# A change to a kernel

A Trainium2 kernel in raw Bass. Each change is traced through the code before it is run; then its result is given, and at the end why.

## The inputs

From the reference program:

~~~python
D_MODEL = 1024
BATCH = 1
SEQ = 2048
DEPTH = 1
DEC_BATCH = 8
DEC_SEQ = 1
PAST_LEN = 512
PAGE_SIZE = 128
D_MIX = D_MODEL
C_CONV = D_MIX // 2
N_HEADS = 8
HEAD_DIM = (D_MIX - C_CONV) // N_HEADS
N_KV_HEADS = 2
GROUP = N_HEADS // N_KV_HEADS
CONV_W = 31
N_IDX_HEADS = 4
IDX_DIM = 64
TOPK_MAX = 256
N_META = 16
NUM_BUCKETS = 32
MAX_DISTANCE = 128
Q_BLOCK = 128
EPS = 1e-6
LN_EPS = 1e-5
PROJ_SIZES = (C_CONV, C_CONV, C_CONV,
              N_HEADS * HEAD_DIM, N_KV_HEADS * HEAD_DIM,
              N_KV_HEADS * HEAD_DIM, N_HEADS * HEAD_DIM,
              N_IDX_HEADS * IDX_DIM, IDX_DIM, N_IDX_HEADS)
PROJ_SPLITS = tuple(int(s) for s in np.cumsum(PROJ_SIZES)[:-1])
D_IN = int(sum(PROJ_SIZES))
kernel_name = "hymba_conformer_dsa_decode_step"
_drawn_inputs = setup_inputs
def setup_inputs(seed: int = 0) -> dict:
    key = jax.random.key(seed)
    ks = jax.random.split(key, 17)
    n_pages = PAST_LEN // PAGE_SIZE
    n_pool = (DEC_BATCH * n_pages * 5) // 4
    nrm = jax.random.normal
    page_table = jax.random.permutation(ks[6], n_pool)[:DEC_BATCH * n_pages].reshape(DEC_BATCH, n_pages).astype(jnp.int32)
    return {
        "x_prompt": nrm(ks[0], (BATCH, SEQ, D_MODEL), jnp.float32),
        "x_sample": nrm(ks[1], (DEC_BATCH, DEC_SEQ, D_MODEL), jnp.float32),
        "cache_k": nrm(ks[2], (DEPTH, n_pool, PAGE_SIZE, N_KV_HEADS, HEAD_DIM), jnp.float32),
        "cache_v": nrm(ks[3], (DEPTH, n_pool, PAGE_SIZE, N_KV_HEADS, HEAD_DIM), jnp.float32),
        "cache_idx_k": nrm(ks[4], (DEPTH, n_pool, PAGE_SIZE, IDX_DIM), jnp.float32),
        "state_conv": 0.5 * nrm(ks[5], (DEPTH, DEC_BATCH, CONV_W - 1, C_CONV), jnp.float32),
        "page_table": page_table,
        "meta_tokens": nrm(ks[7], (N_META, D_MODEL), jnp.float32),
        "rel_bias": 0.5 * nrm(ks[8], (NUM_BUCKETS, N_HEADS), jnp.float32),
        "norm_g": 1.0 + 0.05 * nrm(ks[9], (DEPTH, D_MODEL), jnp.float32),
        "w_in": nrm(ks[10], (DEPTH, D_MODEL, D_IN), jnp.float32) * D_MODEL ** -0.5,
        "conv_w": nrm(ks[11], (DEPTH, CONV_W, C_CONV), jnp.float32) * CONV_W ** -0.5,
        "conv_b": 0.02 * nrm(ks[12], (DEPTH, C_CONV), jnp.float32),
        "conv_ln_g": 1.0 + 0.05 * nrm(ks[13], (DEPTH, C_CONV), jnp.float32),
        "conv_ln_b": 0.02 * nrm(ks[14], (DEPTH, C_CONV), jnp.float32),
        "w_out": nrm(ks[15], (DEPTH, D_MIX, D_MODEL), jnp.float32) * D_MIX ** -0.5,
        "final_norm_g": 1.0 + 0.05 * nrm(ks[16], (D_MODEL,), jnp.float32),
    }
def setup_inputs(seed=0):
    import zlib
    import numpy as np
    out = dict(_drawn_inputs(seed))
    spreads = {}
    factors = {'rel_bias': 3.731, 'conv_b': 5.936, 'conv_ln_g': 3.434, 'conv_ln_b': 8.0}
    for name, (base, spread) in spreads.items():
        noise = np.random.default_rng([zlib.crc32(name.encode()), seed]).standard_normal(out[name].shape)
        drawn = base * np.exp(spread * noise) if base else spread * noise
        out[name] = __import__('jax').numpy.asarray(drawn.astype(out[name].dtype))
    for name, factor in factors.items():
        out[name] = (out[name] * factor).astype(out[name].dtype)
    return out
~~~

## The kernel

This version passes the check below. Parts that the changes do not touch are left out, as marked.

~~~python
import concourse.bass as bass
from concourse import mybir
from contextlib import ExitStack
import math
import numpy as np
f32 = mybir.dt.float32
f32r = mybir.dt.float32r
bf16 = mybir.dt.bfloat16
i32 = mybir.dt.int32
ALU = mybir.AluOpType
ACT = mybir.ActivationFunctionType
AX = mybir.AxisListType
D = 1024
KC = D // 128
SEQ, META = 2048, 16
LP = SEQ + META
P = 128
NT = -(-LP // P)
LAST = NT - 1
LREM = LP - LAST * P
SROW, NS = 32, 8
SCOL, SGRP = 4, 32
C = 512
CC = C // 128
NH, HD, NKV, GRP = 8, 64, 2, 4
# ... lines 26 to 33 left out
NAT = 2 * 128 + 64 + IH
NEG = -1.0e30
EPS, LN_EPS = 1e-6, 1e-5
HALF = 8
SLOTS = NT - HALF
HALVES = ([[14, 15, 16], [11, 12, 13], [8, 9, 10]], [[5, 6, 7], [2, 3, 4], [0, 1]])
# ... lines 40 to 66 left out
def constants():
# ... lines 68 to 73 left out
    for b in range(NS):
        at("e8")[b, srow(b):srow(b) + NH] = 1
        at("e4")[SROW + b, b * IH:(b + 1) * IH] = 1
        at("e8t")[srow(b):srow(b) + NH, b] = 1
    for x in range(BANDX):
        at("band")[t5_bucket(np.array(255 - x)), x] += 1
        at("band")[NBUCKET - 1, x] -= 1
    for s in range(LS):
        at("samp")[t5_bucket(np.array(PAST - s)), s] += 1
        at("samp")[NBUCKET - 1, s] -= 1
    at("iota")[:] = np.tile(np.arange(8), 3)
    at("kk")[:] = TOPK_P
    at("kk")[SROW:SROW + NS, LAST] = TOPK_S
    for r in range(128):
        at("flip")[r, r // WIN * WIN + WIN - 1 - r % WIN] = 1
        at("avg")[r, r % WIN::WIN] = 1.0 / C
    return c
def part(cst, name):
    a, n = CONST_COLS[name]
    return cst[:, a:a + n]
def tile_rows(i):
    if i == 0:
        return [(0, META, "meta", 0), (META, P - META, "x", 0)]
    if i == LAST:
        return [(0, LREM, "x", LAST * P - META), (SROW, NS, "sample", 0)]
    return [(0, P, "x", i * P - META)]
class Jobs:
    def __init__(self, jobs):
        self.jobs = jobs
# ... lines 103 to 108 stand in the diff
    return mem.uw[:, 0:NS * NPAGE * 128].rearrange("p (n d) -> p n d", d=128)
def load_weights(eng, t, mem, n):
    w3 = t.w_in[0].rearrange("(c p) n -> p c n", p=128)
    cols = chunk_columns(*CHUNKS[n // NCHUNK][n % NCHUNK])
    at = 0
    for a, k in cols:
        eng.dma_start(mem.wst[:, n % 2, :, at:at + k], w3[:, :, a:a + k]).then_inc(mem.w_ld[n % 2], 32 // len(cols))
        at += k
def page_no(eng, ptab, n, cache):
    return eng.value_load(ptab[0:1, n:n + 1], min_val=0, max_val=cache.shape[1] - 1)
def load_known_pages(eng, pages, numbers, cache, dst, pages_in):
    for n in pages:
        eng.dma_start(dst[:, n, :], cache[0, bass.ds(numbers[n], 1)].rearrange("o s n d -> (o s) (n d)")).then_inc(pages_in, 16)
def load_pages(eng, pages, ptab, cache, layout, dst, pages_in):
    for n in pages:
        v = page_no(eng, ptab, n, cache)
        eng.dma_start(dst[:, n, :], cache[0, bass.ds(v, 1)].rearrange(layout)).then_inc(pages_in, 16)
def project_norm_and_keys(nc, t, mem):
    jobs = [("xT", 0)]
    for i in range(NT):
        if i + 1 < NT:
            jobs.append(("xT", i + 1))
        if i == 2:
            jobs.append(("bias", 0))
        jobs.append(("nat", i))
        if i:
            jobs.append(("ikT", i - 1))
    jobs.append(("ikT", NT - 1))
    J = Jobs(jobs)
    with ExitStack() as ctx:
        sb = lambda n, s, d=f32: ctx.enter_context(nc.sbuf_tensor(n, s, d))
        sem = lambda n: ctx.enter_context(nc.semaphore(n))
        xst = sb("xst", [128, XS, D])
        xs = mem.relu_stage
        sq = mem.big[:, SCOLS:SCOLS + D]
        ssq = sb("ssq", [128, NT])
        ms = sb("ms", [128, NT])
        rstd = sb("rstd", [128, NT])
        mhalf = sb("mhalf", [128, 1])
        gb = mem.big[:, SCOLS + D:SCOLS + 2 * D]
        wn = sb("wn", [128, KC, NAT])
        wnh = mem.iqs[:, :, :].rearrange("p h t -> p (h t)")[:, 0:KC * NAT].rearrange("p (c n) -> p c n", n=NAT)
        wnl = sb("wnl", [128, KC, NAT], f32r)
        natst = sb("natst", [128, 2, 384])
        bcb = sb("bcb", [32, BANDX])
        relb = sb("relb", [32, NH])
        rrow = mem.rrow
        psum = ctx.enter_context(nc.psum_tensor("psum0", [128, 4, UNIT], f32))
        x_in = [sem(f"x_in{s}") for s in range(XS)]
        c_in, g_in, w_in_s = sem("c_in"), sem("g_in"), sem("w_in_s")
        bias_in, ln_in = sem("bias_in"), sem("ln_in")
        sq_done, rstd_done, xs_done, zeroed = sem("sq_done"), sem("rstd_done"), sem("xs_done"), sem("zeroed")
        pool_step, w_hi, w_lo = sem("pool_step"), sem("w_hi"), sem("w_lo")
# ... lines 162 to 168 stand in the diff
        ikp = index_pages(mem)
# ... lines 170 to 229 stand in the diff
                            sp.dma_start(dst[QA * q:QA * q + QA, :], src[0, P * q:P * q + P].rearrange("(g a) -> a g", a=QA),
                                         allow_slow_non_contiguous=True).then_inc(ln_in, 16)
# ... lines 232 to 251 stand in the diff
                pool.wait_ge(sq_done, i + 1)
# ... lines 253 to 258 stand in the diff
                x_arrived(act, i)
                if i:
                    act.wait_ge(sq_done, i)
# ... lines 262 to 272 stand in the diff
                    if i >= HALF:
# ... lines 274 to 279 stand in the diff
                    nc.scalar.activation(natst[:, i % 2, 0:256], u[:, 0:256], ACT.Copy)
                    nc.scalar.activation(natst[:, i % 2, 256:384].rearrange("p (a d) -> p a d", a=2),
                                         u[:, 256:320].unsqueeze(1).to_broadcast([128, 2, 64]), ACT.Copy).then_inc(nat_done, 1)
                    nc.scalar.activation(mem.iw[:, i], u[:, 320:324], ACT.Copy, scale=float(IH) ** -0.5).then_inc(act_job, 1)
                elif kind == "bias":
                    nc.scalar.activation(rrow[:, :], u[0:NH, 0:BANDX], ACT.Copy).then_inc(act_job, 1)
                else:
                    nc.scalar.activation(mem.ikh[:, i * P:(i + 1) * P], u[:, 0:128], ACT.Copy).then_inc(act_job, 1)
        @block.vector
        def _(dve):
            def scale(i):
                dve.wait_ge(rstd_done, i + 1)
                if i >= 2:
                    dve.wait_ge(pe_job, J.jobs.index(("xT", i - 2)) + 1)
                nc.vector.scalar_tensor_tensor(xs[:, i % 2, :], xst[:, i % XS, :], rstd[:, i:i + 1], gb[:, :], ALU.mult, ALU.mult)\
                  .then_inc(xs_done, 1)
            dve.wait_ge(g_in, 16)
            scale(0)
            for n, (kind, i) in enumerate(J.jobs):
                u = psum[:, n % 4]
                if kind == "xT":
                    if i + 1 < NT:
                        scale(i + 1)
                    dve.wait_ge(act_job, n + 1)
# ... lines 304 to 309 stand in the diff
                                            in1=mem.ikh[:, i * P:(i + 1) * P].bitcast(f32), op=ALU.subtract).then_inc(dve_job, 1)
        @block.tensor
        def _(pe):
            ident = part(mem.cst, "ident")
            for n, (kind, i) in enumerate(J.jobs):
                u = psum[:, n % 4]
                if n >= 4:
                    pe.wait_ge(act_job, n - 3)
                    if J.count(n - 3, ("xT", "ikT")):
                        pe.wait_ge(dve_job, J.count(n - 3, ("xT", "ikT")))
                if kind == "xT":
                    if n == 0:
                        pe.wait_ge(c_in, 16)
                    pe.wait_ge(xs_done, i + 1)
# ... lines 324 to 334 stand in the diff
                elif kind == "bias":
                    pe.wait_ge(bias_in, 32)
                    last = nc.tensor.matmul(u[0:NH, 0:BANDX], relb[:, :], bcb[:, :], start=True, stop=True)
                else:
                    pe.wait_ge(nat_done, i + 1)
                    last = nc.tensor.transpose(u[:, 0:128], natst[:, i % 2, 256:384], ident)
                last.then_inc(pe_job, 1)
INDEXER = [("iq", 0), ("iq", 1)]
OTHERS = [("q", j) for j in range(4)] + [(a, j) for j in range(4) for a in ("ub", "ua")] + \
        [(a, j) for a in ("gc", "ga") for j in range(4)]
IQ_AT = 3
CHUNKS = (INDEXER + OTHERS, OTHERS[:IQ_AT] + INDEXER + OTHERS[IQ_AT:])
NCHUNK = len(CHUNKS[0])
SCORE_AT = {(0, 0): 0, (0, 13): 1, (1, 6): 2}
GROUPS = [[16, 15, 14], [13, 12, 11, 10], [9, 8, 7, 6, 5, 4, 3, 2]]
GMAX = max(len(g) for g in GROUPS)
SCOLS = max(sum(width(i) for i in g) for g in GROUPS)
score_col = lambda g, k: sum(width(i) for i in GROUPS[g][:k])
selected = lambda g: sum(len(x) for x in GROUPS[:g])
SEARCH = 8
TINY = 2.0 ** -100
GATES = ("gc", "ga")
def chunk_columns(name, j):
    if name in ("q", "ga"):
        return [(OFF[name] + 64 * j, 64), (OFF[name] + 256 + 64 * j, 64)]
    return [(OFF[name] + 128 * j, 128)]
KEYS = [range(a, min(a + UNIT // P, NT)) for a in range(0, NT, UNIT // P)]
KEYS_AT = (1, 15)
ROWS_AT, PAGES_AT = (1, 9), ((1, 17), (1, 18), (1, 20), (1, 21))
def select_jobs():
    jobs, late = [], []
# ... lines 366 to 368 left out
    for h, blocks in enumerate(HALVES):
        for c, (name, j) in enumerate(CHUNKS[h]):
# ... lines 371 to 380 left out
            for b in range(len(blocks)):
# ... lines 382 to 386 left out
                if b == 0 and (h, c - 1) == KEYS_AT:
                    jobs.append(("kD", 2, 0))
                if not (name == "iq" and max(blocks[b]) < 2):
                    jobs.append(("proj", h, c, b))
                put_late()
                if name == "ua":
                    late.append(("uT", h, j, b))
    put_late()
    return jobs
def project_and_select(nc, t, mem):
    jobs = select_jobs()
# ... lines 398 to 406 left out
    with ExitStack() as ctx:
        sb = lambda n, s, d=f32: ctx.enter_context(nc.sbuf_tensor(n, s, d))
        sem = lambda n: ctx.enter_context(nc.semaphore(n))
        wst, w_ld = mem.wst, mem.w_ld
        wh = sb("wh", [128, 2, KC, P], f32r)
        wl = sb("wl", [128, 2, KC, P], f32r)
# ... lines 413 to 420 left out
        kn = mem.uw[:, 2 * KC * P:2 * KC * P + NT * P].rearrange("p (i n d) -> p i n d", n=NKV, d=HD)
# ... lines 422 to 429 left out
        we = sb("we", [SROW + NS, NS * IH])
        ws = sb("ws", [NS * IH, NS])
        sscore = run[0:SROW + NS, 0:LS]
# ... lines 433 to 444 left out
        ikp = index_pages(mem)
        ikTs = scores[0:64, SCOLS - NS * PAST:].rearrange("p (b s) -> p b s", b=NS)
        srelu = run[0:NS * IH, UNIT:UNIT + LS]
        x_ld = [sem(f"x_ld{s}") for s in range(HALF)]
        w_hi, w_lo = sem("w_hi1"), sem("w_lo1")
# ... lines 450 to 461 left out
        dmas = lambda kind: {"iq": 4, "q": 4, "ua": 0}.get(kind, 1)
# ... lines 463 to 466 left out
        def made(eng, m):
            if staged_jobs[m][1] in GATES:
                eng.wait_ge(staged, m + 1)
            else:
                eng.wait_ge(combined, sum(1 for s in staged_jobs[:m + 1] if s[1] not in GATES))
        ut_out = [sem(f"ut_out{s}") for s in range(2)]
        def slot_written(eng, m):
            eng.wait_ge(out_s[m % 2], 16 * sum(dmas(s[1]) for s in staged_jobs[m % 2:m + 1:2]))
        def slot_free(eng, m):
            _, kind, j, h, b = staged_jobs[m]
            if kind == "ua":
                eng.wait_ge(pe_job, ut_of[h, j, b][1] + 1)
            else:
                slot_written(eng, m)
        def slots(h, b):
            tiles = HALVES[h][b]
            return tiles[0] - (HALF if h == 0 else 0), len(tiles)
        def write_masks(eng, g):
            for k, i in enumerate(GROUPS[g]):
                eng.wait_ge(mask_ready, selected(g) + k + 1)
                eng.dma_start(t.d_mask[i, :, 0:width(i)], scores[:, score_col(g, k):].bitcast(bf16)[:, 0:width(i)])\
# ... lines 488 to 490 left out
        act_no = lambda n: n + 1 - sum(1 for s in staged_jobs if s[0] <= n)
        block = ctx.enter_context(nc.Block())
        @block.sync
        def _(sp):
            def load_w(n):
                sp.wait_ge(w_lo, n - 1)
                load_weights(sp, t, mem, n)
            def store_staged(m):
                job, kind, j, hh, b = staged_jobs[m]
                s0, k = slots(hh, b)
                cols = slice(s0 * P, (s0 + k) * P)
                tiles = HALVES[hh][b]
                tok = slice(tiles[0] * P, (tiles[-1] + 1) * P)
                s = m % 2
                if kind == "ua":
                    q, n_ut = ut_of[hh, j, b]
                    sp.wait_ge(act_job, act_no(n_ut))
                    sp.dma_start(t.d_un[2 * j:2 * j + 2, :, tiles[0] + 1:tiles[-1] + 2, :].rearrange("e p s c -> p e (s c)"),
# ... lines 509 to 511 left out
                if kind in ("iq", "q"):
                    if kind == "iq" and hh == 1 and j == 0 and b == 0:
                        sp.wait_ge(pe_job, max(x for x in score_jobs if jobs[x][1] in GROUPS[1]) + 1)
                    for part_no, src in enumerate((hst, lst)):
                        for side in range(2):
                            rows = slice(64 * side, 64 * side + 64)
                            to = slice(64 * part_no, 64 * part_no + 64)
                            if kind == "iq":
                                sp.dma_start(iqs[to, 2 * j + side, cols].bitcast(f32),
                                             src[rows, s, 0:k * P].bitcast(f32)).then_inc(out_s[s], 16)
                            else:
                                head = j + 4 * side
                                sp.dma_start(t.d_q[tiles[0]:tiles[-1] + 1, to, head, :].rearrange("i p t -> p i t"),
                                             src[rows, s, 0:k * P].bitcast(f32).rearrange("p (i t) -> p i t", t=P))\
                                  .then_inc(out_s[s], 16)
                else:
                    dst = {"gc": t.d_gc, "ga": t.d_ga}[kind]
# ... lines 529 to 541 left out
            for n, (h, c) in enumerate(uses):
                if (h, c) == ROWS_AT:
                    sp.wait_ge(added, len(score_jobs))
                    sp.dma_start(kn[:, 0:LAST].rearrange("p i n d -> p i (n d)"),
                                 t.nk_p[0, 0, 0:LAST * P].rearrange("(i p) n d -> p i (n d)", p=P)).then_inc(kn_in, 16)
                    sp.dma_start(kn[0:LREM, LAST].rearrange("p n d -> p (n d)"),
                                 t.nk_p[0, 0, LAST * P:LP].rearrange("p n d -> p (n d)")).then_inc(kn_in, 16)
                if (h, c) in PAGES_AT:
                    part_no = PAGES_AT.index((h, c))
                    if part_no == 0:
                        sp.wait_ge(pe_job, jobs.index(("kT", 2, 0)) + 1)
                    if part_no >= 2:
                        sp.wait_ge(w_lo, len(uses) + part_no - 3)
                    m = NS * NPAGE // 4
                    k = (2, 3, 0, 1)[part_no] * m
                    load_known_pages(sp, range(k, k + m), mem.numbers, t.cache_k, kpage, mem.pg_in)
                if 4 <= n + 2 < len(uses):
                    load_w(n + 2)
                for m, (job, kind, j, hh, b) in enumerate(staged_jobs):
# ... lines 561 to 571 left out
            for k in range(GMAX):
                sp.wait_ge(mask_out[k], 16 * sum(1 for g in GROUPS if k < len(g)))
        @block.gpsimd
        def _(pool):
            def low(n):
                pool.wait_ge(w_hi, n + 1)
                nc.gpsimd.tensor_tensor(out=wl[:, n % 2], in0=wst[:, n % 2], in1=wh[:, n % 2].bitcast(f32),
                                        op=ALU.subtract).then_inc(w_lo, 1)
# ... lines 580 to 584 left out
            own = slice(LAST * P + SROW, LAST * P + SROW + NS)
            nc.gpsimd.tensor_tensor(out=iks[:, :], in0=mem.ikh[0:64, own].bitcast(f32), in1=mem.ikl[0:64, own].bitcast(f32),
                                    op=ALU.add).then_inc(iks_done, 1)
            for n, job in enumerate(jobs):
# ... lines 589 to 593 left out
                _, kind, j, hh, b = staged_jobs[m]
                k = slots(hh, b)[1] * P
                s = m % 2
                if kind in GATES:
                    continue
                pool.wait_ge(staged, m + 1)
                if kind in ("iq", "q"):
                    nc.gpsimd.tensor_tensor(out=lst[:, s, 0:k], in0=fst[:, s, 0:k], in1=hst[:, s, 0:k].bitcast(f32),
                                            op=ALU.subtract).then_inc(combined, 1)
                elif kind == "ua":
# ... lines 604 to 608 left out
        def _(act):
            def high(n):
# ... lines 611 to 613 left out
                nc.scalar.activation(wh[:, n % 2], wst[:, n % 2], ACT.Copy).then_inc(w_hi, 1)
            high(0)
            high(1)
            nc.scalar.activation(negative[:, :], part(mem.cst, "ident"), ACT.Copy, scale=-1.0).then_inc(negative_done, 1)
            masks_at = {min(n for n, j in enumerate(jobs) if j[0] == "score" and j[1] in GROUPS[g]): g - 1 for g in range(1, len(GROUPS))}
            rows_at = {jobs.index(("proj", 0, NCHUNK - 1, b)): b for b in range(len(HALVES[0]))}
            bias_rows_at = first[0, 4]
            for n, job in enumerate(jobs):
# ... lines 622 to 629 left out
                if n in rows_at:
                    s0, k = slots(0, rows_at[n])
                    for i in range(min(s0 + k, HALF) - 1, s0 - 1, -1):
                        act.dma_start(mem.xh[:, i].rearrange("p c t -> p (c t)").bitcast(f32), t.d_xh[i]).then_inc(x_ld[i], 16)
                        act.dma_start(mem.xl[:, i].rearrange("p c t -> p (c t)").bitcast(f32), t.d_xl[i]).then_inc(x_ld[i], 16)
                u = psum[:, n % 4]
                if job[0] == "proj":
                    _, h, c, b = job
                    kind, j = CHUNKS[h][c]
                    k = slots(h, b)[1] * P
                    if kind == "ub":
# ... lines 641 to 649 left out
                    if kind in ("iq", "q"):
                        if h == 0 and b == 0:
                            cols = u[:, 2 * P + SROW:2 * P + SROW + NS]
                            act.wait_ge(zero_pad, 2)
                            if kind == "iq":
                                for side in range(2):
                                    nc.scalar.activation(iqpad[:, 2 * j + side::NS * IH + IH], cols[64 * side:64 * side + 64],
                                                         ACT.Copy, scale=0.125)
                            else:
                                for side in range(2):
                                    rows = slice(64 * side, 64 * side + 64)
                                    h = j + 4 * side
                                    nc.scalar.activation(qpad_rows[rows, :, h:h + SCOL * SGRP:SGRP], cols[rows].rearrange("p (r c) -> p r c", r=2),
                                                         ACT.Copy, scale=0.125).then_inc(qpad_done, 1)
                        nc.scalar.activation(fst[:, s, 0:k], u[:, 0:k], ACT.Copy, scale=0.125)
                        nc.scalar.activation(hst[:, s, 0:k], u[:, 0:k], ACT.Copy, scale=0.125).then_inc(staged, 1)
                    elif kind == "ua":
                        nc.scalar.activation(fst[:, s, 0:k], u[:, 0:k], ACT.Copy).then_inc(staged, 1)
# ... lines 668 to 674 left out
                elif job[0] == "uT":
# ... lines 676 to 681 left out
                    nc.scalar.activation(ut[:, q % 2, :, 0:k].rearrange("p e i c -> p i e c"),
                                         u[:, 0:k * P].rearrange("p (i e c) -> p i e c", e=2, c=CB), ACT.Copy).then_inc(act_job, 1)
                elif job[0] in ("kT", "kD"):
                    to = mem.kh if job[0] == "kT" else mem.kl
                    tok = slice(KEYS[job[1]][0] * P, width(KEYS[job[1]][-1]))
                    k = tok.stop - tok.start
                    if job[1] < 2:
                        nc.scalar.activation(to[:, job[2], tok], u[:, 0:k], ACT.Copy).then_inc(act_job, 1)
                    else:
                        nc.scalar.activation(to[:, :, tok], u[:, 0:NKV * k].rearrange("p (n t) -> p n t", t=k), ACT.Copy)\
                          .then_inc(act_job, 1)
                elif job[0] == "we":
                    nc.scalar.activation(ws[:, :], u[0:NS * IH, 0:NS], ACT.Copy).then_inc(act_job, 1)
                elif job[0] == "page":
                    nc.scalar.activation(ikTs[:, job[1]], u[0:64, 0:PAST], ACT.Copy).then_inc(act_job, 1)
                elif job[0] == "ss":
                    nc.scalar.activation(srelu, u[0:NS * IH, 0:LS], ACT.Relu).then_inc(act_job, 1)
                elif job[0] == "sw":
                    nc.scalar.activation(sscore[SROW:SROW + NS, :], u[SROW:SROW + NS, 0:LS], ACT.Copy).then_inc(act_job, 1)
            write_masks(act, len(GROUPS) - 1)
        @block.tensor
        def _(pe):
# ... lines 704 to 709 left out
            for n, job in enumerate(jobs):
# ... lines 711 to 713 left out
                if job[0] == "proj":
                    _, h, c, b = job
                    w = uses.index((h, c))
                    s0, k = slots(h, b)
                    if b == 0:
                        pe.wait_ge(w_lo, w + 1)
# ... lines 720 to 722 left out
                    for cc in range(KC):
                        for e, (a, x) in enumerate(((wh, mem.xh), (wh, mem.xl), (wl, mem.xh))):
                            last = nc.tensor.matmul(u[:, 0:k * P], a[:, w % 2, cc, :], x[:, s0:s0 + k, cc, :],
                                                    start=(cc == 0 and e == 0), stop=(cc == KC - 1 and e == 2))
# ... lines 727 to 741 left out
                elif job[0] == "kT":
                    pe.wait_ge(kn_in, 32)
                    tiles = KEYS[job[1]]
# ... lines 745 to 783 left out
        def _(dve):
# ... lines 785 to 795 left out
            for gno, tiles in enumerate(GROUPS):
# ... lines 797 to 805 left out
                for c, i in enumerate(tiles):
                    if gno:
                        for k, x in enumerate(GROUPS[gno - 1]):
                            if score_col(gno - 1, k) < score_col(gno, c + 1) and score_col(gno, c) < score_col(gno - 1, k + 1):
                                dve.wait_ge(mask_out[k], 16 * sum(1 for g in GROUPS[:gno] if k < len(g)))
# ... lines 811 to 865 left out
                def count(at, into):
                    for c, i in enumerate(tiles):
                        V.tensor_scalar(hit[:, 0:width(i)], sc[c], at[:, c:c + 1] if len(at.shape) == 2 else at[:, c], 0.0,
                                        ALU.is_ge, ALU.add, accum_out=into[:, c:c + 1])
                        dr()
# ... lines 871 to 989 left out
def attend_and_convolve(nc, t, mem):
# ... lines 991 to 1038 left out
    with ExitStack() as ctx:
        sb = lambda n, s, d=f32: ctx.enter_context(nc.sbuf_tensor(n, s, d))
        sem = lambda n: ctx.enter_context(nc.semaphore(n))
# ... lines 1042 to 1092 left out
        ptab = mem.ptab
# ... lines 1094 to 1133 left out
        def rows_read(eng, n):
            p = last_step(n)
            eng.wait_ge(nm_ready, units_before(p + 1))
        @block.sync
        def _(sp):
            sp.dma_start(qp[:, :, :].rearrange("p a b -> p (a b)"), t.d_qs).then_inc(s_in, 16)
            sp.dma_start(own[:, 0:128], t.nk_s[0, :, 0].rearrange("b n d -> b (n d)")).then_inc(s_in, 16)
            sp.dma_start(own[:, 128:256], t.nv_s[0, :, 0].rearrange("b n d -> b (n d)")).then_inc(s_in, 16)
            sp.dma_start(m16b[:, :], t.d_mask[LAST, SROW:SROW + NS, 0:LS]).then_inc(s_in, 16)
# ... lines 1143 to 1149 left out
            def load_tile(n):
# ... lines 1151 to 1154 left out
                if n == 0:
                    sp.wait_ge(q16_zero, 1)
                    for side in range(NKV):
                        at = slice(64 * side, 64 * side + 64)
                        sp.dma_start(q16[:, side, at].rearrange("p (h t) -> p h t", t=LREM).bitcast(f32),
                                     t.d_q[i, :, GRP * side:GRP * side + GRP, 0:LREM]).then_inc(q_in[s], 16)
                    for h in range(NH):
                        sp.dma_start(mask[h * LREM:(h + 1) * LREM, s, 0:LP], t.d_mask[i, 0:LREM, 0:LP]).then_inc(m_in[s], 16)
# ... lines 1163 to 1168 left out
            def load_windows(q):
# ... lines 1170 to 1175 left out
                for r in range(2):
# ... lines 1177 to 1179 left out
                    sp.dma_start(ht[a0:a2, :, :].rearrange("p m c -> p (m c)"),
                                 bass.AP(t.d_cw.tensor, b * HROWS * CB, [[CB, WROWS], [1, WIN * CB]])).then_inc(ht_in, 16)
# ... lines 1182 to 1190 left out
                    sp.dma_start(uw[a1:a1 + 1, NWP:NW, :], t.d_un[b:b + 1, SROW:SROW + NS, NT, :]).then_inc(uw_in, 16)
            load_tile(0)
            for h in range(NH):
                sp.dma_start(band16[h * LREM:(h + 1) * LREM, :],
                             bass.AP(t.d_r.tensor, P - 1 + h * BANDX, [[NH * BANDX - 1, LREM], [1, P + LREM]])).then_inc(b16_in, 16)
            sp.dma_start(band[:, :, :], bass.AP(t.d_r.tensor, P - 1, [[NH * BANDX - 1, P], [BANDX, NH], [1, 2 * P]])).then_inc(band_in, 16)
            sp.dma_start(vs[:, 0:LAST, :], t.nv_p[0, 0, 0:LAST * P].rearrange("(i p) n d -> p i (n d)", p=P)).then_inc(v_in, 16)
            sp.dma_start(vs[0:LREM, LAST, :], t.nv_p[0, 0, LAST * P:LP].rearrange("p n d -> p (n d)")).then_inc(v_in, 16)
# ... lines 1199 to 1316 left out
        def _(act):
            A = nc.scalar
            def evac(job, out, src):
                act.wait_ge(pe_pt, pt_no[job] + 1)
                A.activation(out, src, ACT.Copy).then_inc(act_pt, 1)
# ... lines 1322 to 1325 left out
            A.activation(relrep[:, :, :], rel[:, :].unsqueeze(1).to_broadcast([32, P // NH, NH]), ACT.Copy).then_inc(rel_done, 1)
            act.wait_ge(s_in, 64)
            A.activation(m16[:, :], m16b[:, :], ACT.Copy, scale=-NEG, bias=NEG).then_inc(m16_done, 1)
# ... lines 1329 to 1332 left out
            def sample_values():
                act.wait_ge(pe_pt, pt_no["sV", 0] + 1)
                pt = PT[:, pt_no["sV", 0] % 2, 0:2 * P].rearrange("p (r c x) -> p r c x", r=2, x=SGRP)
                for r in range(2):
                    for side in range(2):
                        rows, at = slice(64 * side, 64 * side + 64), NH * r + GRP * side
# ... lines 1339 to 1397 left out
        def _(dve):
# ... lines 1399 to 1425 left out
            def subtract_mean(k):
                y, n = norm_windows(k, yc), norm_count(k)
                dve.wait_ge(act_pt, act_copies(("M", k)))
                TT(y, y, norm_flat(k, mean[:, k % 2]).unsqueeze(len(y.shape) - 1).to_broadcast(y.shape), ALU.subtract).then_inc(sub_done, 1)
# ... lines 1430 to 1513 left out
        def _(pe):
# ... lines 1515 to 1578 left out
            def transposes(p, g):
                pt = take_pt(("T", p, g))
                for at, (q, side, b) in enumerate(turned_blocks(p, g)):
                    if b == 0:
                        pe.wait_ge(exp_done, units_before(p) + units(p).index((q, side)) + 1)
# ... lines 1584 to 1588 left out
            def products(p, g):
# ... lines 1590 to 1593 left out
                for q, b in groups(p)[g]:
                    rows = min(P, width(i) - b * P)
# ... lines 1596 to 1644 left out
            for r in range(NS // SCOL):
                for g in range(NPAGE + 1):
                    for c in range(SCOL):
                        b, rows = SCOL * r + c, slice(SGRP * c, SGRP * c + SGRP)
# ... lines 1649 to 1709 left out
BLOCKS = [[LAST], [0, 1]] + [list(range(i, min(i + 4, LAST))) for i in range(2, LAST, 4)]
def mix_out(nc, t, mem):
    order = [i for b in BLOCKS for i in b]
    NB = len(BLOCKS)
    with ExitStack() as ctx:
        sb = lambda n, s, d=f32: ctx.enter_context(nc.sbuf_tensor(n, s, d))
        sem = lambda n: ctx.enter_context(nc.semaphore(n))
# ... lines 1717 to 1734 left out
        eps_set, zeroed = sem("eps_set"), sem("zeroed3")
        swish_in, block_done, hi_done, lo_done, pe_o, res_done, sq_done, rstd_done, fin_done = [sem(x) for x in
            ("swish_in", "block_done", "hi_done", "lo_done", "pe_o", "res_done", "sq_done3", "rstd_done3", "fin_done")]
        w_hi, w_lo = sem("wo_hi"), sem("wo_lo")
# ... lines 1739 to 1742 left out
        x_in = [sem(f"x_in3{s}") for s in range(2)]
# ... lines 1744 to 1756 left out
        def _(sp):
            def load_block(k):
                tiles = BLOCKS[k]
                tok = slice(tiles[0] * P, (tiles[-1] + 1) * P)
                w = len(tiles) * P
                if k >= 3:
                    sp.wait_ge(lo_done, sum(len(b) for b in BLOCKS[1:k - 1]))
# ... lines 1764 to 1773 left out
            def load_x(n):
                i = order[n]
                if i == LAST:
                    sp.wait_ge(zeroed, 1)
                if n >= 2:
                    sp.wait_ge(res_done, n - 1)
                for p0, rows, what, r0 in tile_rows(i):
                    src = {"meta": t.meta_tokens, "x": t.x_prompt[0], "sample": t.x_sample[:, 0, :]}[what]
                    sp.dma_start(xr[p0:p0 + rows, n % 2, :], src[r0:r0 + rows, :]).then_inc(x_in[n % 2], 16)
# ... lines 1783 to 1793 left out
            sp.dma_start(new_p[kept:], t.d_un[:, 0:LREM, NT, :].rearrange("b p c -> p b c")).then_inc(uso_out, 16)
            sp.dma_start(t.nconv_s[0, :, TAPS - 2, :].rearrange("s (b c) -> s b c", c=CB),
                         t.d_un[:, SROW:SROW + NS, NT, :].rearrange("b s c -> s b c")).then_inc(uso_out, 16)
            for n, i in enumerate(order):
# ... lines 1798 to 1805 left out
                rows = [(META, P - META, "p", 0)] if i == 0 else \
                    ([(0, LREM, "p", LAST * P - META), (SROW, NS, "s", 0)] if i == LAST else [(0, P, "p", i * P - META)])
                for p0, r, what, r0 in rows:
                    dst = t.y_prompt[0, r0:r0 + r, :] if what == "p" else t.y_sample[:, 0, :]
                    sp.dma_start(dst, fin[p0:p0 + r, n % 2, :]).then_inc(o_out[n % 2], 16)
            outs = [2] + [1] * (NT - 1)
            for s in range(2):
                sp.wait_ge(o_out[s], 16 * sum(outs[s::2]))
            sp.wait_ge(uso_out, 64)
        def x_arrived(eng, n):
            eng.wait_ge(x_in[n % 2], 16 * sum(n_x[n % 2:n + 1:2]))
        def out_written(eng, n):
            eng.wait_ge(o_out[n % 2], 16 * sum(([2] + [1] * (NT - 1))[n % 2:n + 1:2]))
        @block.gpsimd
        def _(pool):
            G = nc.gpsimd
            G.memset(xr[:, 0, :], 0.0).then_inc(zeroed, 1)
            n = 0
            for what, k in schedule:
                if what == "tile":
# ... lines 1826 to 1832 left out
                    G.tensor_tensor(out=fl[:, s, CC:KC], in0=am[:, s], in1=fh[:, s, CC:KC].bitcast(f32), op=ALU.subtract).then_inc(lo_done, 1)
# ... lines 1834 to 1836 left out
        def _(act):
            A = nc.scalar
            def w_high(c):
# ... lines 1840 to 1843 left out
                A.activation(wh[:, c, :], wst[:, c, :], ACT.Copy).then_inc(w_hi, 1)
            act.wait_ge(eps_set, 1)
            n = 0
            def highs(n):
# ... lines 1848 to 1854 left out
                A.activation(fh[:, s, CC:KC], am[:, s], ACT.Copy).then_inc(hi_done, 1)
# ... lines 1856 to 1862 left out
            for what, k in schedule:
# ... lines 1864 to 1870 left out
                if k == 0:
# ... lines 1872 to 1874 left out
                    A.activation(fh[:, 0, CC:KC], am[:, 0], ACT.Copy).then_inc(am_hi0, 1)
# ... lines 1876 to 1883 left out
                    A.activation(fh[:, 0, 0:CC], gc0[:, :, :], ACT.Copy).then_inc(gc_hi0, 1)
# ... lines 1885 to 1896 left out
        def _(dve):
# ... lines 1898 to 1902 left out
            def w_low(c):
                dve.wait_ge(w_hi, W_ORDER.index(c) + 1)
                TT(wl[:, c, :], wst[:, c, :], wh[:, c, :].bitcast(f32), ALU.subtract).then_inc(w_lo, 1)
# ... lines 1906 to 1915 left out
            for what, k in dve_schedule:
# ... lines 1917 to 1927 left out
                if k == 0:
                    w_low(CC)
                    dve.wait_ge(am_hi0, 1)
                    TT(fl[:, 0, CC:KC], am[:, 0], fh[:, 0, CC:KC].bitcast(f32), ALU.subtract).then_inc(am_lo0, 1)
# ... lines 1932 to 1936 left out
                    TT(fl[:, 0, 0:CC], gc0[:, :, :], fh[:, 0, 0:CC].bitcast(f32), ALU.subtract).then_inc(gc_lo0, 1)
# ... lines 1938 to 1945 left out
        def _(pe):
            T = nc.tensor
            n = 0
            for what, k in schedule:
                if what == "tile":
# ... lines 1951 to 1955 left out
                    for x, c in enumerate(W_ORDER):
                        if n == 0:
                            pe.wait_ge(w_lo, x + 1)
# ... lines 1959 to 1976 left out
        self.kh, self.kl, self.iqs, self.uw, self.relu_stage, self.ptab, self.pg_in = kh, kl, iqs, uw, relu_stage, ptab, pg_in
        self.numbers = numbers
        self.cst, self.iw, self.xh, self.xl, self.ikh, self.ikl = cst, iw, xh, xl, ikh, ikl
        self.scores, self.rrow = scores, rrow
def build(nc, t):
    scratch = lambda name, shape, dt: nc.dram_tensor(name, shape, dt, kind="Internal").ap()
    t.d_xh = scratch("d_xh", (HALF, 128, D), f32)
    t.d_xl = scratch("d_xl", (HALF, 128, D), f32)
# ... lines 1985 to 1994 left out
    with ExitStack() as ctx:
# ... lines 1996 to 2001 left out
        with ExitStack() as carry:
# ... lines 2003 to 2006 left out
            kept = dict(kh=keys, kl=iqs[:, :, :].rearrange("p h t -> p (h t)")[:, 0:NKV * NT * P].rearrange("p (n t) -> p n t", n=NKV),
                        uw=uw, ptab=sc("ptab", [1, NS * NPAGE], i32), pg_in=carry.enter_context(nc.semaphore("pg_in")), numbers=[])
            halves = lambda at: uw[:, at:at + 2 * KC * P].rearrange("p (s x) -> p s x", s=2)
            with ExitStack() as proj:
                sp = lambda n, s, d=f32: proj.enter_context(nc.sbuf_tensor(n, s, d))
                mem = OnChip(cst=cst, lg=lg, lb=lb, iw=sp("iw", [128, NT, IH]),
                             xh=sp("xh", [128, SLOTS, KC, P], f32r), xl=sp("xl", [128, SLOTS, KC, P], f32r),
# ... lines 2014 to 2034 left out
    t.x_prompt = inp("x_prompt")
    t.x_sample = inp("x_sample")
    t.cache_k = inp("cache_k")
    t.cache_v = inp("cache_v")
    t.cache_idx_k = inp("cache_idx_k")
    t.state_conv = inp("state_conv")
    t.page_table = inp("page_table")
    t.meta_tokens = inp("meta_tokens")
# ... lines 2043 to 2054 left out
    t.nk_p = out("nk_p")
    t.nv_p = out("nv_p")
    t.nik_p = out("nik_p")
    t.nconv_p = out("nconv_p")
    t.nk_s = out("nk_s")
    t.nv_s = out("nv_s")
    t.nik_s = out("nik_s")
# ... lines 2062 to 2073 left out
~~~

## The check

Each version is built for the chip and then run in the instruction-level simulator with its race detector on. The run must end, and the outputs must be finite and agree with the reference within bounds. A version can fail by a data race, a semaphore race, a deadlock, NaN or inf, wrong values, a read of memory that it has not written, or a refusal by the build. The simulator fills memory that was never written with NaN and refuses most reads of bytes that still belong to an earlier tile. The race detector takes semaphore waits and drains, with what follows from them, as order. Queue order serves between TensorE's matmuls and transposes, except in the row-tile case below; on another engine it does not order a compute instruction's write after an earlier compute instruction's read, whatever the distance. It also counts as data races, when nothing orders them, two engines on one PSUM bank and 32-partition quadrant, reads included; two matmuls from different row tiles of one tiling mode into one bank and quadrant; and two Pool instructions in which different Q7 cores both read or both write the same 16 partitions, the cores being counted from each operand's start partition. A wait on an engine's compute instruction covers its earlier compute instructions. Most reads of SBUF or PSUM bytes last written under another tensor's name are refused, padding included.

## Change 1, to the kernel above

~~~diff
--- before.py
+++ after.py
@@ -103,6 +103,7 @@
     def count(self, n, kinds):
         return sum(1 for j in self.jobs[:n] if j[0] in kinds)
 XS = 3
+TAIL = NT - 4
 def index_pages(mem):
     return mem.scores[:, 0:NS * NPAGE * 64].rearrange("p (n d) -> p n d", d=64)
 def key_pages(mem):
@@ -162,7 +163,7 @@
         pe_job, act_job, dve_job = sem("pe_job0"), sem("act_job0"), sem("dve_job0")
         nat_done = sem("nat_done")
         spill = [sem(f"x_spill{s}") for s in range(HALF)]
-        nat_out = [sem(f"nat_out{s}") for s in range(2)]
+        nat_out, nat_tail = [[sem(f"{x}{s}") for s in range(2)] for x in ("nat_out", "nat_tail")]
         n_in = [len(tile_rows(i)) for i in range(NT)]
         ptab = mem.ptab
         ptab_in, pages_in = sem("ptab_in"), sem("pages_in")
@@ -170,60 +171,54 @@
         def x_arrived(eng, i):
             eng.wait_ge(x_in[i % XS], 16 * sum(n_in[i % XS:i + 1:XS]))
         def nat_written(eng, i):
-            n = sum(3 * n for n in ([1] * LAST + [2])[i % 2:i + 1:2])
-            eng.wait_ge(nat_out[i % 2], 16 * n)
+            tiles = range(i % 2, i + 1, 2) if i < TAIL else range(TAIL + (i - TAIL) % 2, i + 1, 2)
+            eng.wait_ge((nat_out if i < TAIL else nat_tail)[i % 2], 16 * sum(3 if x < LAST else 6 for x in tiles))
+        def write_natural(eng, i):
+            eng.wait_ge(nat_done, i + 1)
+            done = (nat_out if i < TAIL else nat_tail)[i % 2]
+            n = natst[:, i % 2]
+            for p0, rows, what in ([(0, P, "p")] if i < LAST else [(0, LREM, "p"), (SROW, NS, "s")]):
+                r = slice(i * P, i * P + rows)
+                ko = t.nk_p[0, 0, r] if what == "p" else t.nk_s[0, :, 0]
+                vo = t.nv_p[0, 0, r] if what == "p" else t.nv_s[0, :, 0]
+                io = t.nik_p[0, 0, r] if what == "p" else t.nik_s[0, :, 0]
+                q = slice(p0, p0 + rows)
+                eng.dma_start(ko.rearrange("t n d -> t (n d)"), n[q, 0:128]).then_inc(done, 16)
+                eng.dma_start(vo.rearrange("t n d -> t (n d)"), n[q, 128:256]).then_inc(done, 16)
+                eng.dma_start(io, n[q, 256:320]).then_inc(done, 16)
         def slot(i):
             return i if i < HALF else i - HALF
+        spill_at = {s + s // 2: s for s in range(HALF)}
+        def load_x(eng, i):
+            if i >= XS:
+                eng.wait_ge(xs_done, i - XS + 1)
+            if i == LAST:
+                eng.wait_ge(zeroed, 1)
+            for p0, n, what, r0 in tile_rows(i):
+                src = {"meta": t.meta_tokens, "x": t.x_prompt[0], "sample": t.x_sample[:, 0, :]}[what]
+                eng.dma_start(xst[p0:p0 + n, i % XS, :], src[r0:r0 + n, :]).then_inc(x_in[i % XS], 16)
         block = ctx.enter_context(nc.Block())
         @block.sync
         def _(sp):
-            def load_x(i):
-                if i >= XS:
-                    sp.wait_ge(xs_done, i - XS + 1)
-                if i == LAST:
-                    sp.wait_ge(zeroed, 1)
-                for p0, n, what, r0 in tile_rows(i):
-                    src = {"meta": t.meta_tokens, "x": t.x_prompt[0], "sample": t.x_sample[:, 0, :]}[what]
-                    sp.dma_start(xst[p0:p0 + n, i % XS, :], src[r0:r0 + n, :]).then_inc(x_in[i % XS], 16)
-            def write_natural(i):
-                sp.wait_ge(nat_done, i + 1)
-                n = natst[:, i % 2]
-                for p0, rows, what in ([(0, P, "p")] if i < LAST else [(0, LREM, "p"), (SROW, NS, "s")]):
-                    r = slice(i * P, i * P + rows)
-                    ko = t.nk_p[0, 0, r] if what == "p" else t.nk_s[0, :, 0]
-                    vo = t.nv_p[0, 0, r] if what == "p" else t.nv_s[0, :, 0]
-                    io = t.nik_p[0, 0, r] if what == "p" else t.nik_s[0, :, 0]
-                    q = slice(p0, p0 + rows)
-                    sp.dma_start(ko.rearrange("t n d -> t (n d)"), n[q, 0:128]).then_inc(nat_out[i % 2], 16)
-                    sp.dma_start(vo.rearrange("t n d -> t (n d)"), n[q, 128:256]).then_inc(nat_out[i % 2], 16)
-                    sp.dma_start(io, n[q, 256:320]).then_inc(nat_out[i % 2], 16)
-            load_x(0)
             sp.dma_start(gb[:, :], t.norm_g[0].unsqueeze(0).to_broadcast([128, D])).then_inc(g_in, 16)
-            load_x(1)
             sp.dma_start(mem.cst[:, :], t.consts[:, 0:NCONST]).then_inc(c_in, 16)
             w3 = t.w_in[0].rearrange("(c p) n -> p c n", p=128)
             sp.dma_start(wn[:, :, 0:256], w3[:, :, OFF["k"]:OFF["k"] + 256]).then_inc(w_in_s, 16)
             sp.dma_start(wn[:, :, 256:NAT], w3[:, :, OFF["ik"]:OFF["ik"] + 68]).then_inc(w_in_s, 16)
-            load_x(2)
             sp.dma_start(bcb[:, :], t.consts[0:32, NCONST:NCONST + BANDX]).then_inc(bias_in, 16)
             sp.dma_start(relb[:, :], t.rel_bias).then_inc(bias_in, 16)
             sp.dma_start(ptab[:, :], t.page_table.rearrange("b n -> (b n)").unsqueeze(0)).then_inc(ptab_in, 16)
             sp.wait_ge(ptab_in, 16)
-            for i in range(NT + 1):
-                if i < NT:
-                    if i + XS < NT:
-                        load_x(i + XS)
-                    if i < HALF:
-                        sp.wait_ge(dve_job, J.count(J.jobs.index(("xT", i)) + 1, ("xT", "ikT")))
-                        sp.dma_start(t.d_xh[i], mem.xh[:, slot(i)].rearrange("p c t -> p (c t)").bitcast(f32)).then_inc(spill[i], 16)
-                        sp.dma_start(t.d_xl[i], mem.xl[:, slot(i)].rearrange("p c t -> p (c t)").bitcast(f32)).then_inc(spill[i], 16)
-                    if i < LAST:
-                        for n in range(2 * i, 2 * i + 2):
-                            mem.numbers.append(page_no(sp, ptab, n, t.cache_idx_k))
-                            sp.dma_start(ikp[:, n, :], t.cache_idx_k[0, bass.ds(mem.numbers[n], 1)].rearrange("o s d -> (o s) d"))\
-                              .then_inc(pages_in, 16)
-                if i:
-                    write_natural(i - 1)
+            for i in range(LAST):
+                if i in spill_at:
+                    m = spill_at[i]
+                    sp.wait_ge(dve_job, J.count(J.jobs.index(("xT", m)) + 1, ("xT", "ikT")))
+                    sp.dma_start(t.d_xh[m], mem.xh[:, slot(m)].rearrange("p c t -> p (c t)").bitcast(f32)).then_inc(spill[m], 16)
+                    sp.dma_start(t.d_xl[m], mem.xl[:, slot(m)].rearrange("p c t -> p (c t)").bitcast(f32)).then_inc(spill[m], 16)
+                for n in range(2 * i, 2 * i + 2):
+                    mem.numbers.append(page_no(sp, ptab, n, t.cache_idx_k))
+                    sp.dma_start(ikp[:, n, :], t.cache_idx_k[0, bass.ds(mem.numbers[n], 1)].rearrange("o s d -> (o s) d"))\
+                      .then_inc(pages_in, 16)
                 if i == HALF:
                     for dst, src in ((mem.lg, t.conv_ln_g), (mem.lb, t.conv_ln_b)):
                         for q in range(NQ):
@@ -232,20 +227,20 @@
                 if i == LAST - 2:
                     for n in range(2):
                         load_weights(sp, t, mem, n)
+            for i in range(TAIL, NT):
+                write_natural(sp, i)
             sp.wait_ge(ln_in, 16 * 2 * NQ)
-            nat_written(sp, LAST)
-            nat_written(sp, LAST - 1)
+            for i in (TAIL - 2, TAIL - 1, LAST - 1, LAST):
+                nat_written(sp, i)
             sp.wait_ge(pages_in, 16 * NS * NPAGE)
             for s in range(HALF):
                 sp.wait_ge(spill[s], 32)
         @block.gpsimd
         def _(pool):
+            load_x(pool, 0)
+            load_x(pool, 1)
             nc.gpsimd.memset(mhalf[:, :], -0.5).then_inc(pool_step, 1)
             for i in range(NT):
-                if i == 2:
-                    pool.wait_ge(w_hi, 1)
-                    nc.gpsimd.tensor_tensor(out=wnl[:, :, :], in0=wn[:, :, :], in1=wnh[:, :, :].bitcast(f32),
-                                            op=ALU.subtract).then_inc(w_lo, 1)
                 if i == LAST - XS + 1:
                     pool.wait_ge(xs_done, LAST - XS + 1)
                     nc.gpsimd.memset(xst[:, LAST % XS, :], 0.0).then_inc(zeroed, 1)
@@ -253,6 +248,10 @@
                 nc.gpsimd.tensor_scalar(ms[:, i:i + 1], ssq[:, i:i + 1], 1.0 / D, EPS, ALU.mult, ALU.add).then_inc(pool_step, 1)
                 pool.wait_ge(pool_step, i + 2)
                 nc.gpsimd.tensor_tensor(out=rstd[:, i:i + 1], in0=ms[:, i:i + 1], in1=mhalf[:, :], op=ALU.pow).then_inc(rstd_done, 1)
+                if i + 2 < NT:
+                    load_x(pool, i + 2)
+                if i >= 4:
+                    write_natural(pool, i - 4)
         @block.scalar
         def _(act):
             def square(i):
@@ -262,11 +261,7 @@
                 nc.scalar.activation(sq[:, :], xst[:, i % XS, :], ACT.Square, accum_out=ssq[:, i:i + 1]).then_inc(sq_done, 1)
             square(0)
             square(1)
-            act.wait_ge(w_in_s, 32)
-            nc.scalar.activation(wnh[:, :, :], wn[:, :, :], ACT.Copy).then_inc(w_hi, 1)
             for n, (kind, i) in enumerate(J.jobs):
-                if kind == "xT" and i + 2 < NT:
-                    square(i + 2)
                 act.wait_ge(pe_job, n + 1)
                 u = psum[:, n % 4]
                 if kind == "xT":
@@ -274,6 +269,12 @@
                         if i < 2 * HALF:
                             act.wait_ge(spill[i - HALF], 32)
                     nc.scalar.activation(mem.xh[:, slot(i)].rearrange("p c t -> p (c t)"), u, ACT.Copy).then_inc(act_job, 1)
+                    if i == 0:
+                        act.wait_ge(w_in_s, 32)
+                        for c in (slice(0, KC // 2), slice(KC // 2, KC)):
+                            nc.scalar.activation(wnh[:, c, :], wn[:, c, :], ACT.Copy).then_inc(w_hi, 1)
+                    if i + 2 < NT:
+                        square(i + 2)
                 elif kind == "nat":
                     if i >= 2:
                         nat_written(act, i - 2)
@@ -304,6 +305,11 @@
                     nc.vector.tensor_tensor(out=mem.xl[:, slot(i)].rearrange("p c t -> p (c t)"), in0=u,
                                             in1=mem.xh[:, slot(i)].rearrange("p c t -> p (c t)").bitcast(f32),
                                             op=ALU.subtract).then_inc(dve_job, 1)
+                    if i == 0:
+                        for k, c in enumerate((slice(0, KC // 2), slice(KC // 2, KC))):
+                            dve.wait_ge(w_hi, k + 1)
+                            nc.vector.tensor_tensor(out=wnl[:, c, :], in0=wn[:, c, :], in1=wnh[:, c, :].bitcast(f32),
+                                                    op=ALU.subtract).then_inc(w_lo, 1)
                 elif kind == "ikT":
                     dve.wait_ge(act_job, n + 1)
                     nc.vector.tensor_tensor(out=mem.ikl[:, i * P:(i + 1) * P], in0=u[:, 0:128],
@@ -324,11 +330,11 @@
                     for c in range(KC):
                         last = nc.tensor.transpose(u[:, c * P:(c + 1) * P], xs[:, i % 2, c * P:(c + 1) * P], ident)
                 elif kind == "nat":
-                    if i == 0:
-                        pe.wait_ge(w_lo, 1)
                     pe.wait_ge(dve_job, J.count(J.jobs.index(("xT", i)) + 1, ("xT", "ikT")))
                     xh, xl = mem.xh[:, slot(i)], mem.xl[:, slot(i)]
                     for c in range(KC):
+                        if i == 0 and c % (KC // 2) == 0:
+                            pe.wait_ge(w_lo, 1 + c // (KC // 2))
                         for k, (a, b) in enumerate(((xh, wnh), (xh, wnl), (xl, wnh))):
                             last = nc.tensor.matmul(u[:, 0:NAT], a[:, c, :], b[:, c, :], start=(c == 0 and k == 0),
                                                     stop=(c == KC - 1 and k == 2))
~~~

### Trace

1. The diff, hunk by hunk.
 - `TAIL = NT - 4` is new.
 - Semaphores: `nat_out` keeps two, and `nat_tail` adds two.
 - `nat_written` counts by range. `write_natural` and `load_x` become helpers taking an engine. `spill_at` is new.
 - Sync: the x loads leave. The loop is now spills, index pages, lg/lb and weights; then tiles TAIL..LAST of `natst` are stored and four final waits follow.
 - Pool: takes the x loads and natural stores 0..12, and drops the `wnl` subtraction.
 - Scalar: `wnh` is made in two halves after the first xT copy, and `square(i + 2)` moves behind that copy.
 - Vector: makes `wnl` in two halves in job xT 0.
 - Tensor: nat 0 waits `w_lo` 1 at c=0 and 2 at c=4.

2. Constants: LP=2064, NT=17, LAST=16, LREM=16, TAIL=13, XS=3, HALF=8, SLOTS=9. Job order: xT0, xT1, nat0, xT2, nat1, ikT0, xT3, bias, nat2, ikT1, and so on, with xT(i+1), nat i, ikT(i-1) per round.

3. Are all tiles loaded once? Pool issues 0 and 1 up front, then `load_x(pool, i + 2)` for i=0..14 gives 2..16. For tile j>=3 the wait is `xs_done >= j - 2`, so tile j-3 in the same `xst` slot has been scaled. Its square ended earlier, because `scale` waits `rstd_done`, which Pool raises after `sq_done`. So the slot is free of both readers.

4. Tile 16: at Pool i=14, `pool.wait_ge(xs_done, 14)`, then memset of slot 16%3=1 (last held tile 13, scaled as the 14th), then `zeroed`. `load_x(16)` comes later in that trip and waits `zeroed >= 1`. The memset-to-DMA order is explicit, and rows no DMA fills are zeros, not unwritten bytes.

5. Semaphore counts on `x_in`: slot 0 receives 32 for tile 0 (two DMAs), then 16 for tile 3. Could tile 3's increments meet the wait for 32? Its load waits `xs_done 1`, which follows `rstd_done 1`, `sq_done 1` and Scalar's wait on tile 0. Ordered. The same chain holds for each later slot reuse.

6. Does Pool's queue deadlock against Scalar? Pool trip i needs `sq_done i+1`, that is square(i), issued after Scalar's xT(i-2) copy.
 - First: squares 0 and 1 precede the jobs. Pool 0 produces rstd 0 and loads x2; `square(2)` follows the xT0 copy and finds x2 coming.
 - Middle, i=8: square(8) follows xT6 and needs x8, loaded at Pool 6. `load_x(10)` needs xs_done 8, i.e. scale(7), issued by Vector at xT6 with rstd 7 from Pool 7. `write_natural(4)` then waits nat_done 5; Scalar's nat 4 waits `nat_written(2)`, stored at Pool 6.
 - General: Scalar at nat i waits for stores of tile i-2, made at Pool i+2. That trip needs square(i+2), which Scalar issues right after xT i, before nat i, and xs_done i+2, i.e. scale(i+1) at Vector's xT i. Both are earlier than nat i, so no cycle.

7. The tail: nat 14 waits `nat_written(12)`, stored at Pool 16. Pool 16 needs square(16), after xT14, which precedes nat 14; x16 was loaded at Pool 14. The memset wait at Pool 14 needs scale(13) at Vector's xT12. Vector must have passed ikT9 first, hence nat 10, hence tile 8 stored at Pool 12. That is done already. Closed.

8. Natural store counts. `nat_out[0]` holds tiles 0,2..12: 7×3×16=336; `nat_out[1]` holds 1..11: 288. For 13, `range(13, 14, 2)` gives 48 on `nat_tail[1]`; 15 gives 96; 14 gives 48 on `nat_tail[0]`; 16 gives (3+6)×16=144. Sync's final waits (11, 12, 15, 16) are exactly the totals of all four. Tile i+2's increments follow `nat_done i+3`, which Scalar raises only after waiting for tile i, so no partial wait can be met by a later tile's bytes. Each semaphore is fed by one queue only.

9. `natst` slot reuse across the hand-over: Scalar's nat 14 (slot 0) waits tile 12 on Pool's semaphore; nat 15 (slot 1) waits tile 13 on `nat_tail[1]`; nat 16 waits tile 14. The transpose ikT(i-2) read of the slot precedes nat i in the job list, and Scalar waits `pe_job n+1`. `nat_done` sits on the second copy and covers the first 256 columns too.

10. Sync: `spill_at` keys are 0,1,3,4,6,7,9,10, all inside range(16), so all eight spills are issued. Each waits `dve_job` for its xT m only. xT8..15 on Scalar wait `spill[0..7]`; xT7 depends on none of those. Sync never blocks on Pool before its own stores, so tile 13's store is reached. Pages: 2 per trip, 16 trips, 32 numbers, as the count `NS * NPAGE` expects.

11. Without the natural stores in Sync's loop, the weight loads and lg/lb now start earlier. Previously `load_weights` came after nat_done 13 only. Could `mem.wst` share bytes with something in use? Its binding is in the lines left out. `xs`, `sq`, `gb`, `xst` and `natst` stay live to the last tile, so sharing any of those would have raced already; a share with something finished by tile 12 is not shown. Pages use `scores` columns 0..2047, while `sq` and `gb` start at SCOLS of `big`, beyond them by the same numbering. No fault visible.

12. Weights. Scalar waits `w_in_s 32` (both DMAs), then writes `wnh[:, 0:4]` and `[:, 4:8]`, w_hi 1 and 2. Vector waits w_hi k+1 and writes the same half of `wnl`. Tensor waits w_lo 1 before c=0 and 2 before c=4; w_lo implies w_hi, so both operands of each half are ready. Does Vector's new wait block Scalar? `act_job 1` is raised before the weight copies, and scale(1) is issued before them in Vector. No loop. The pause sits inside one accumulation group; no other group opens in that unit's bank meanwhile, since reuse waits for job n-3. Thus `has_written` stays intact.

13. Operand legality: Pool touches no PSUM; its DMAs are fp32 to fp32, and the Trainium skill's DMA page allows plain copies from that queue. Vector's subtraction has both SBUF inputs at partition 0, so the quadrant hang condition is not met. Successive squares write `sq`, each behind `sq_done`. Pool's remaining compute operands all start at partition 0, so each core keeps its own 16 partitions.

14. Weighing: no cycle, miscount or unordered pair appears. The riskiest new access is the `natst` reuse across Pool and Sync stores, closed by `nat_written(act, i - 2)` with its split counts. The residue is the hidden binding of `wst`. The forecast is a pass.

Verdict before the run: it passes the check (chance of passing: 87 in 100).

### Result

The version passed the check. It also gave the right result on a Trainium2 chip.

## Why change 1 passed

A near version failed with a semaphore race:

~~~text
SemaphoreRace: Activation (I-737) waits for semaphore $107 x_first >= 32, which can be met by SP (I-52) (incremented it to 16), SP (I-53) (incremented it to 32) and also by SP (I-55) (incremented it to 48), SP (I-59) (incremented it to 64): on hardware the wait may pass after either.
~~~

From that version to this one (the hunks that bear on the fault; 9 others are left out):

~~~diff
--- before.py
+++ after.py
@@ -155,5 +156,5 @@
         rrow = mem.rrow
         psum = ctx.enter_context(nc.psum_tensor("psum0", [128, 4, UNIT], f32))
-        x_first, x_in = sem("x_first"), [sem(f"x_in{s}") for s in range(XS)]
+        x_in = [sem(f"x_in{s}") for s in range(XS)]
         c_in, g_in, w_in_s = sem("c_in"), sem("g_in"), sem("w_in_s")
         bias_in, ln_in = sem("bias_in"), sem("ln_in")
@@ -169,11 +170,21 @@
         ikp = index_pages(mem)
         def x_arrived(eng, i):
-            if i < XS:
-                eng.wait_ge(x_first, 16 * sum(n_in[:i + 1]))
-            else:
-                eng.wait_ge(x_in[i % XS], 16 * sum(n_in[i % XS + XS:i + 1:XS]))
+            eng.wait_ge(x_in[i % XS], 16 * sum(n_in[i % XS:i + 1:XS]))
         def nat_written(eng, i):
-            n = sum(3 * n for n in ([1] * LAST + [2])[i % 2:i + 1:2])
-            eng.wait_ge(nat_out[i % 2], 16 * n)
+            tiles = range(i % 2, i + 1, 2) if i < TAIL else range(TAIL + (i - TAIL) % 2, i + 1, 2)
+            eng.wait_ge((nat_out if i < TAIL else nat_tail)[i % 2], 16 * sum(3 if x < LAST else 6 for x in tiles))
+        def write_natural(eng, i):
+            eng.wait_ge(nat_done, i + 1)
+            done = (nat_out if i < TAIL else nat_tail)[i % 2]
+            n = natst[:, i % 2]
+            for p0, rows, what in ([(0, P, "p")] if i < LAST else [(0, LREM, "p"), (SROW, NS, "s")]):
+                r = slice(i * P, i * P + rows)
+                ko = t.nk_p[0, 0, r] if what == "p" else t.nk_s[0, :, 0]
+                vo = t.nv_p[0, 0, r] if what == "p" else t.nv_s[0, :, 0]
+                io = t.nik_p[0, 0, r] if what == "p" else t.nik_s[0, :, 0]
+                q = slice(p0, p0 + rows)
+                eng.dma_start(ko.rearrange("t n d -> t (n d)"), n[q, 0:128]).then_inc(done, 16)
+                eng.dma_start(vo.rearrange("t n d -> t (n d)"), n[q, 128:256]).then_inc(done, 16)
+                eng.dma_start(io, n[q, 256:320]).then_inc(done, 16)
         def slot(i):
             return i if i < HALF else i - HALF
@@ -186,16 +197,13 @@
             for p0, n, what, r0 in tile_rows(i):
                 src = {"meta": t.meta_tokens, "x": t.x_prompt[0], "sample": t.x_sample[:, 0, :]}[what]
-                eng.dma_start(xst[p0:p0 + n, i % XS, :], src[r0:r0 + n, :]).then_inc(x_in[i % XS] if i >= XS else x_first, 16)
+                eng.dma_start(xst[p0:p0 + n, i % XS, :], src[r0:r0 + n, :]).then_inc(x_in[i % XS], 16)
         block = ctx.enter_context(nc.Block())
         @block.sync
         def _(sp):
-            load_x(sp, 0)
             sp.dma_start(gb[:, :], t.norm_g[0].unsqueeze(0).to_broadcast([128, D])).then_inc(g_in, 16)
-            load_x(sp, 1)
             sp.dma_start(mem.cst[:, :], t.consts[:, 0:NCONST]).then_inc(c_in, 16)
             w3 = t.w_in[0].rearrange("(c p) n -> p c n", p=128)
             sp.dma_start(wn[:, :, 0:256], w3[:, :, OFF["k"]:OFF["k"] + 256]).then_inc(w_in_s, 16)
             sp.dma_start(wn[:, :, 256:NAT], w3[:, :, OFF["ik"]:OFF["ik"] + 68]).then_inc(w_in_s, 16)
-            load_x(sp, 2)
             sp.dma_start(bcb[:, :], t.consts[0:32, NCONST:NCONST + BANDX]).then_inc(bias_in, 16)
             sp.dma_start(relb[:, :], t.rel_bias).then_inc(bias_in, 16)
~~~

The easiest break is the arrival count of the x tiles. In the near version tiles 0, 1 and 2 all raised `x_first`. Of these three, only tile 0 makes two DMAs, so `x_arrived` for it waits 32. Nothing held back tiles 1 and 2, whose loads SP issues without a wait on tile 0. The message shows this: the wait for 32 can be met by I-52 and I-53 (likely tile 0), or also by I-55 and I-59 (likely tiles 1 and 2). The Trainium skill's DMA page gives the rule: two DMAs in flight on one semaphore can fill its count before the earlier has landed.

Here `.then_inc(x_in[i % XS], 16)` gives tiles 0, 1 and 2 a semaphore each. The next tile on the same one, three later, is issued only after `eng.wait_ge(xs_done, i - XS + 1)`. `xs_done` follows `rstd_done`, which follows `sq_done`, which follows Scalar's `x_arrived`. So tile 3's 16 cannot enter tile 0's wait for 32. All x loads also come from Pool alone. The natural stores keep the same discipline: `nat_out` is raised by Pool, `nat_tail` by Sync, and tile i + 2 is stored only after Scalar has waited for tile i.

The trace in hindsight. Step 5 decided it: it asked the near version's question and closed it with the `xs_done` chain; steps 8 and 9 closed the stores. Three slips change nothing.
- Step 10, "Sync never blocks on Pool": each spill waits `dve_job`, which needs Pool's `rstd_done`; that spill needs no job past an earlier xT, so no cycle.
- Step 11, "after nat_done 13 only": at i=14 the old code ran `write_natural(13)`, waiting for `nat_done` 14.
- Step 12, "reuse waits for job n-3": `act_job` reaching n-3 covers jobs up to n-4, the last user of that unit.

Step 11 leaned on left-out bindings for `wst`, `big` and `scores`; the pass settles those doubts for the simulator, and the chip result was right.

To carry over. When DMA loads move to another queue or change semaphores, list for each wait every DMA that raises that semaphore, and check that those beyond its count are issued only after the waiter has passed, or only after the DMAs that it counts have completed.
